# A change to a kernel

A Trainium2 kernel in Tile for eight cores. Each change is traced through the code before it is run; then its result is given, and at the end why.

## The inputs

From the reference program:

~~~python
D_MODEL = 1024
BATCH = 1
SEQ = 1024
DEPTH = 1
HEAD_DIM = 64
SB_HEADS = 8
DIFF_HEADS = 4
SB_WIDTH = SB_HEADS * HEAD_DIM
DIFF_QK_WIDTH = DIFF_HEADS * 2 * HEAD_DIM
DIFF_V_WIDTH = DIFF_HEADS * 2 * HEAD_DIM
N_BRANCHES = 2
IN_WIDTH = 3 * SB_WIDTH + 2 * DIFF_QK_WIDTH + DIFF_V_WIDTH + N_BRANCHES * D_MODEL
D_FF = 4 * D_MODEL
BLOCK_Q = 128
ROPE_THETA = 10000.0
LN_EPS = 1e-5
RMS_EPS = 1e-5
DEEPNORM_ALPHA = (2.0 * DEPTH) ** 0.25
DEEPNORM_BETA = (8.0 * DEPTH) ** -0.25
kernel_name = "hybrid_stickbreak_diffattn_gated_deepnorm"
_drawn_inputs = setup_float32
def setup_float32(seed: int = 0) -> dict:
    key = jax.random.key(0)
    ks = jax.random.split(key, 17)
    f32 = jnp.float32
    def dense(k, shape, fan_in, gain=1.0):
        return jax.random.normal(k, shape, f32) * (fan_in ** -0.5) * gain
    x = jax.random.normal(ks[0], (BATCH, SEQ, D_MODEL), f32)
    w_in = dense(ks[1], (DEPTH, D_MODEL, IN_WIDTH), D_MODEL)
    col_gain = np.ones((IN_WIDTH,), np.float32)
    col_gain[2 * SB_WIDTH:3 * SB_WIDTH] = DEEPNORM_BETA
    v_b_start = 3 * SB_WIDTH + 2 * DIFF_QK_WIDTH
    col_gain[v_b_start:v_b_start + DIFF_V_WIDTH] = DEEPNORM_BETA
    w_in = w_in * jnp.asarray(col_gain)
    w_branch_a = dense(ks[2], (DEPTH, SB_WIDTH, D_MODEL), SB_WIDTH, DEEPNORM_BETA)
    w_branch_b = dense(ks[3], (DEPTH, DIFF_V_WIDTH, D_MODEL), DIFF_V_WIDTH, DEEPNORM_BETA)
    w_out = dense(ks[4], (DEPTH, D_MODEL, D_MODEL), D_MODEL, DEEPNORM_BETA)
    lambda_q1 = 0.1 * jax.random.normal(ks[5], (DEPTH, HEAD_DIM), f32)
    lambda_k1 = 0.1 * jax.random.normal(ks[6], (DEPTH, HEAD_DIM), f32)
    lambda_q2 = 0.1 * jax.random.normal(ks[7], (DEPTH, HEAD_DIM), f32)
    lambda_k2 = 0.1 * jax.random.normal(ks[8], (DEPTH, HEAD_DIM), f32)
    subln_gain = 1.0 + 0.02 * jax.random.normal(ks[9], (DEPTH, 2 * HEAD_DIM), f32)
    ln1_gain = 1.0 + 0.02 * jax.random.normal(ks[10], (DEPTH, D_MODEL), f32)
    ln1_bias = 0.02 * jax.random.normal(ks[11], (DEPTH, D_MODEL), f32)
    w_ff1 = dense(ks[12], (DEPTH, D_MODEL, D_FF), D_MODEL, DEEPNORM_BETA)
    w_ff2 = dense(ks[13], (DEPTH, D_FF, D_MODEL), D_FF, DEEPNORM_BETA)
    ln2_gain = 1.0 + 0.02 * jax.random.normal(ks[14], (DEPTH, D_MODEL), f32)
    ln2_bias = 0.02 * jax.random.normal(ks[15], (DEPTH, D_MODEL), f32)
    return {"x": x, "w_in": w_in, "w_branch_a": w_branch_a, "w_branch_b": w_branch_b, "w_out": w_out,
            "lambda_q1": lambda_q1, "lambda_k1": lambda_k1, "lambda_q2": lambda_q2, "lambda_k2": lambda_k2,
            "subln_gain": subln_gain, "ln1_gain": ln1_gain, "ln1_bias": ln1_bias,
            "w_ff1": w_ff1, "w_ff2": w_ff2, "ln2_gain": ln2_gain, "ln2_bias": ln2_bias}
def setup_float32(seed=0):
    import zlib
    import numpy as np
    out = dict(_drawn_inputs(seed))
    spreads = {}
    factors = {'lambda_q1': 200.0,
     'lambda_k1': 5.066,
     'lambda_q2': 7.383,
     'lambda_k2': 8.0,
     'subln_gain': 27.045,
     'ln1_gain': 8.082,
     'ln1_bias': 7.798,
     'ln2_gain': 23.935,
     'ln2_bias': 23.699,
     'w_branch_a': 2.901}
    for name, (base, spread) in spreads.items():
        noise = np.random.default_rng([zlib.crc32(name.encode()), seed]).standard_normal(out[name].shape)
        drawn = base * np.exp(spread * noise) if base else spread * noise
        out[name] = __import__('jax').numpy.asarray(drawn.astype(out[name].dtype))
    for name, factor in factors.items():
        out[name] = (out[name] * factor).astype(out[name].dtype)
    return out
def setup_inputs():
    return {k: jnp.asarray(v).astype(jnp.bfloat16) for k, v in setup_float32(0).items()}
~~~

## The kernel

This version passes the check below.

~~~python
import math
import numpy as np
import ml_dtypes
from concourse import bass, mybir
from concourse.libnrt import CoreAddress, get_dma_mask_from_physical
from concourse.replica_groups import logical_to_physical_core_id
_ALL = ("core_a", "core_b", "hbm")
BF = mybir.dt.bfloat16
F32 = mybir.dt.float32
ACT = mybir.ActivationFunctionType
ALU = mybir.AluOpType
AX = mybir.AxisListType
ALPHA = 2.0 ** 0.25
EPS = 1e-5
LAM_INIT = 0.8 - 0.6 * math.exp(0.0)
NEG = -1.0e30
def input_shard_spec():
    return {}
def _route(arm, rank):
    phys = logical_to_physical_core_id(arm.logical - arm.logical % 8 + rank, arm.node_id_4)
    to = CoreAddress.from_physical(phys)
    return to.pnc, to.rid, get_dma_mask_from_physical(arm.pa.phys, phys)
def _arrivals(arm, ranks):
    first = arm.logical - arm.logical % 8
    masks = [get_dma_mask_from_physical(logical_to_physical_core_id(first + rank, arm.node_id_4), arm.pa.phys) for rank in ranks]
    return sum(bin(mask).count("1") for mask in masks)
def _consts():
    i = np.arange(128)
    ident = np.eye(128)
    k, q = i[:, None], i[None, :]
    m_incl = np.where(k <= q, 0.0, NEG)
    ntri = np.where(k >= q, -1.0, 0.0)
    nstr = np.where(k < q, -1.0, 0.0)
    perm = np.zeros((128, 128))
    for h in (0, 64):
        for m in range(32):
            perm[h + m + 32, h + m] = -1.0
            perm[h + m, h + m + 32] = 1.0
    mats = np.stack([ident, m_incl, ntri, nstr, perm], axis=1)
    inv = 10000.0 ** (-np.arange(0, 64, 2, dtype=np.float32) / np.float32(64))
    ang = np.arange(1024, dtype=np.float32)[None, :] * inv.astype(np.float32)[:, None]
    cos, sin = np.cos(ang), np.sin(ang)
    cs = np.stack([np.concatenate([cos, cos, cos, cos]), np.concatenate([sin, sin, sin, sin])], axis=1)
    cs[:64] *= 0.125
    return mats.astype(ml_dtypes.bfloat16), cs.astype(ml_dtypes.bfloat16)
class Tri:
    def __init__(self, tile):
        self.tile = tile
    def __getitem__(self, key):
        _, b, q = key
        at = 1024 * b - 64 * b * (b - 1) - 128 * b
        return self.tile[:, at + q.start:at + q.stop]
def kernel(tc, ins, outs):
    nc = tc.nc
    out = outs[0]
    groups = [list(range(8))]
    mats_np, cs_np = _consts()
    mats_d = nc.inline_tensor(mats_np, name="own_mats")
    cs_d = nc.inline_tensor(cs_np, name="own_cossin")
    x_d = ins["x"][0]
    win_d = ins["w_in"][0]
    pid_s = nc.sync.partition_id()
    pid_a = nc.scalar.partition_id()
    sync_dep = mybir.DependencyInfo(mybir.DependencyClass.Sync, mybir.DependencyReason.DATA)
    def kp(ap):
        return ap.rearrange("(t p) c -> p t c", p=128)
    bulk = []
    later = []
    def load(out, in_, after=None):
        d = nc.sync.dma_start(out=out, in_=in_)
        if after is not None:
            tc.add_manual_dep(d.ins, after.ins.name, sync_dep, reason="exchange first")
        if len(bulk) >= 3:
            tc.add_manual_dep(d.ins, bulk[-3].ins.name, sync_dep, reason="pace")
        bulk.append(d)
    def issue(n, after=None):
        for dst, src in later[:n]:
            load(dst, src, after)
            after = None
        del later[:n]
    with (
        tc.sbuf_pool(name="pers", bufs=1) as pers,
        tc.sbuf_pool(name="share", bufs=1) as share,
        tc.sbuf_pool(name="late", bufs=1) as late,
        tc.psum_pool(name="ps", bufs=1) as ps,
        tc.manual_schedule(engines={mybir.EngineType.PE, mybir.EngineType.Activation, mybir.EngineType.DVE, mybir.EngineType.SP, mybir.EngineType.Pool}),
    ):
        mats = pers.tile([128, 5, 128], BF, name="mats")
        ident = mats[:, 0, :]
        xrow = pers.tile([128, 1024], BF, name="xrow")
        wbra = share.tile([128, 4, 1024], BF, name="wbra", offset=0)
        wbrb = share.tile([128, 4, 1024], BF, name="wbrb", offset=8192)
        wout = share.tile([128, 8, 1024], BF, name="wout", offset=16384)
        wff1 = pers.tile([128, 8, 4096], BF, name="wff1")
        wff2a = pers.tile([128, 4, 1024], BF, name="wff2a")
        lnp = pers.tile([128, 4, 1024], BF, name="lnp")
        lncol = pers.tile([128, 2, 8], BF, name="lncol")
        lncol_f = pers.tile([128, 2, 8], F32, name="lncol_f")
        sublg = pers.tile([128, 1], BF, name="sublg")
        sublg_f = pers.tile([128, 1], F32, name="sublg_f")
        lam4 = pers.tile([128, 4, 64], BF, name="lam4")
        lamt = pers.tile([128, 8], F32, name="lamt")
        lamp = pers.tile([128, 2, 64], F32, name="lamp")
        mhalf = pers.tile([128, 4], F32, name="mhalf")
        nc.gpsimd.memset(mhalf[:], -0.5)
        epst = pers.tile([128, 1], F32, name="epst")
        nc.gpsimd.memset(epst[:], EPS)
        g_send = [pers.tile([128, 8, 128], BF, name=f"g_send{g}") for g in range(2)]
        g_recv = [pers.tile([128, 8, 128], BF, name=f"g_recv{g}") for g in range(2)]
        ya_send = pers.tile([128, 8, 64], BF, name="ya_send")
        ya_recv = pers.tile([128, 8, 64], BF, name="ya_recv")
        yd_send = pers.tile([128, 8, 128], BF, name="yd_send")
        yd_recv = pers.tile([128, 8, 128], BF, name="yd_recv")
        vd_recv = pers.tile([128, 8, 64], BF, name="vd_recv")
        xT = late.tile([128, 8, 1024], BF, name="xT", offset=0)
        wG = late.tile([128, 8, 256], BF, name="wG", offset=16384)
        coll_cm = tc.collective(replica_groups=groups, shared_outs=[g_recv[0][:], g_recv[1][:], yd_recv[:], ya_recv[:], vd_recv[:]], sems=5)
        coll = coll_cm.__enter__()
        def a2a(n, dst, src):
            inc = coll.remote_dma_broadcast_einops(dst[:], src[:], remote_sem=coll.sems[n], rearrange="R p S f -> S p R f")
            coll.wait_inc(coll.sems[n], inc, acquire=[dst[:]])
            return coll.last_trigger
        def mm(shape=(128, 512), dtype=F32):
            return ps.tile(list(shape), dtype, name="mm", tag="mm", bufs=6)
        def keep_warm(n, src=None):
            src = xrow[:, 0:512] if src is None else src
            spare = mm()
            for _ in range(n):
                nc.tensor.matmul(spare[:], src[:, 0:128], src, start=True, stop=True)
        with tc.sbuf_pool(name="ph1", bufs=1) as p1:
            wA = p1.tile([128, 8, 256], BF, name="wA")
            wV = p1.tile([128, 8, 128], BF, name="wV")
            vd_send = p1.tile([128, 8, 64], BF, name="vd_send")
            sq2 = p1.tile([128, 1024], BF, name="sq2")
            skA = p1.tile([128, 1024], BF, name="skA")
            kz = p1.tile([128, 1024], BF, name="kz")
            dq = p1.tile([128, 1024], BF, name="dq")
            dk = p1.tile([128, 1024], BF, name="dk")
            vv = p1.tile([128, 8, 193], BF, name="vv")
            cs = p1.tile([128, 2, 1024], BF, name="cs")
            draw = p1.tile([128, 1024], BF, name="draw")
            dt1 = p1.tile([128, 512], BF, name="dt1")
            dt2 = p1.tile([128, 512], BF, name="dt2")
            m2 = p1.tile([128, 2, 8], F32, name="m2")
            negmb = p1.tile([128, 8], BF, name="negmb")
            rl = p1.tile([128, 8], F32, name="rl")
            st = p1.tile([128, 16], F32, name="st")
            px_cm = tc.sbuf_pool(name="px", bufs=1)
            px = px_cm.__enter__()
            x_sb = px.tile([128, 8, 1024], BF, name="x_sb")
            nc.vector.memset(dt1[:], 0.0)
            keep_warm(6, dt1[:])
            nc.vector.memset(kz[64:128, :], 0.0)
            nc.gpsimd.memset(dq[64:128, :], 0.0)
            nc.gpsimd.memset(dk[64:128, :], 0.0)
            nc.gpsimd.memset(dk[64:65, :], 1.0)
            nc.vector.memset(vv[:, :, 192:193], 1.0)
            def wcol(pid, base, w):
                return kp(win_d[:, bass.ds(pid * w + base, w)])
            def xload(i):
                nc.sync.dma_start(out=x_sb[:, i, :], in_=x_d[i * 128:(i + 1) * 128, :])
            nc.scalar.dma_start(out=mats[:, 0:1, :], in_=mats_d[:, 0:1, :])
            nc.scalar.activation(out=rl[:, 0:1], in_=mhalf[:, 0:1], func=ACT.Softplus)
            for i in range(4):
                xload(i)
            nc.sync.dma_start(out=wA[:, :, 0:64], in_=wcol(pid_s, 0, 64))
            nc.sync.dma_start(out=wA[:, :, 64:128], in_=wcol(pid_s, 512, 64))
            xload(4)
            nc.sync.dma_start(out=wA[:, :, 128:192], in_=wcol(pid_s, 1536, 64))
            nc.sync.dma_start(out=wA[:, :, 192:256], in_=wcol(pid_s, 2048, 64))
            for i in range(5, 8):
                xload(i)
            nc.sync.dma_start(out=mats[:, 1:5, :], in_=mats_d[:, 1:5, :])
            nc.sync.dma_start(out=cs[:], in_=cs_d[:])
            nc.sync.dma_start(out=wV[:, :, 0:64], in_=wcol(pid_s, 1024, 64))
            nc.sync.dma_start(out=wV[:, :, 64:128], in_=wcol(pid_s, 2560, 64))
            nc.sync.dma_start(out=wG[:], in_=wcol(pid_s, 3072, 256))
            for n, nm in enumerate(("lambda_q1", "lambda_k1", "lambda_q2", "lambda_k2")):
                nc.sync.dma_start(out=lam4[:, n, :], in_=ins[nm][0:1, :].broadcast_to([128, 64]))
            nc.sync.dma_start(out=sublg[:], in_=ins["subln_gain"].rearrange("o d -> d o"))
            nc.sync.dma_start(out=lncol[:, 0, :], in_=ins["ln1_gain"][0].rearrange("(t p) -> p t", p=128))
            nc.sync.dma_start(out=lncol[:, 1, :], in_=ins["ln1_bias"][0].rearrange("(t p) -> p t", p=128))
            nc.sync.dma_start(out=xrow[:], in_=x_d[bass.ds(pid_s * 128, 128), :])
            wb, wa, wo, w1, w2 = (kp(ins[nm][0]) for nm in ("w_branch_b", "w_branch_a", "w_out", "w_ff1", "w_ff2"))
            for dst, src in ((wbrb, wb), (wbra, wa)):
                for c in range(2):
                    later.append((dst[:, 2 * c:2 * c + 2, :], src[:, 2 * c:2 * c + 2, :]))
            for c in range(4):
                later.append((wout[:, 2 * c:2 * c + 2, :], wo[:, 2 * c:2 * c + 2, :]))
            for c in range(16):
                later.append((wff1[:, :, c * 256:(c + 1) * 256], w1[:, :, c * 256:(c + 1) * 256]))
            for n, nm in enumerate(("ln1_gain", "ln1_bias", "ln2_gain", "ln2_bias")):
                later.append((lnp[:, n, :], ins[nm][0:1, :].broadcast_to([128, 1024])))
            for c in range(2):
                later.append((wff2a[:, 2 * c:2 * c + 2, :], w2[:, 2 * c:2 * c + 2, :]))
            issue(17)
            def xpose(i):
                tp = mm((128, 8, 128), BF)
                for t in range(8):
                    nc.tensor.transpose(tp[:, t, :], x_sb[:, i, t * 128:(t + 1) * 128], ident)
                cols = slice(i * 128, (i + 1) * 128)
                if i == 4:
                    nc.scalar.copy(out=xT[:, :, cols], in_=tp[:])
                elif i == 7:
                    nc.scalar.copy(out=xT[:, 0:4, cols], in_=tp[:, 0:4, :])
                    nc.vector.tensor_copy(out=xT[:, 4:8, cols], in_=tp[:, 4:8, :])
                else:
                    nc.vector.tensor_copy(out=xT[:, :, cols], in_=tp[:])
            def proj_s(h):
                hs = slice(h * 512, (h + 1) * 512)
                pa = mm()
                for t in range(8):
                    nc.tensor.matmul(pa[:], wA[:, t, 0:128], xT[:, t, hs], start=t == 0, stop=t == 7)
                nc.scalar.activation(out=sq2[0:64, hs], in_=pa[0:64, :], func=ACT.Copy, scale=0.125)
                nc.vector.tensor_copy(out=kz[0:64, hs], in_=pa[64:128, :])
                nc.vector.tensor_copy(out=sq2[64:128, hs], in_=sq2[0:64, hs])
            def key_steps(h):
                lo, hi = max(128, 512 * h), 512 * (h + 1)
                nc.vector.tensor_copy(out=skA[0:64, hi - 512:hi], in_=kz[0:64, hi - 512:hi])
                nc.vector.tensor_scalar(out=skA[64:128, lo - 128:hi - 128], in0=kz[0:64, lo:hi], scalar1=-1.0, scalar2=None, op0=ALU.mult)
            def proj_d(h):
                hs = slice(h * 512, (h + 1) * 512)
                pd = mm()
                for t in range(8):
                    nc.tensor.matmul(pd[:], wA[:, t, 128:256], xT[:, t, hs], start=t == 0, stop=t == 7)
                nc.scalar.copy(out=draw[:, hs], in_=pd[:])
            def rope(h):
                hs = slice(h * 512, (h + 1) * 512)
                pr = mm()
                nc.tensor.matmul(pr[:], mats[:, 4, :], draw[:, hs], start=True, stop=True)
                (nc.gpsimd if h == 0 else nc.vector).tensor_tensor(out=dt1[:], in0=draw[:, hs], in1=cs[:, 0, hs], op=ALU.mult)
                nc.vector.tensor_tensor(out=dt2[:], in0=pr[:], in1=cs[:, 1, hs], op=ALU.mult)
                nc.vector.tensor_tensor(out=dq[0:64, hs], in0=dt1[0:64, :], in1=dt2[0:64, :], op=ALU.add)
                nc.vector.tensor_tensor(out=dk[0:64, hs], in0=dt1[64:128, :], in1=dt2[64:128, :], op=ALU.add)
            def cols(b, h):
                return max(128 * b, 512 * h), 512 * (h + 1)
            def keep(block, op):
                nc.gpsimd.affine_select(out=block, in_=block, pattern=[[1, 128]], compare_op=op, fill=0.0, base=0, channel_multiplier=-1)
            def pass_a(b, h):
                lo, hi = cols(b, h)
                n = hi - lo
                z = mm()
                nc.tensor.matmul(z[:, 0:n], kz[:, 128 * b:128 * b + 128], sq2[:, lo:hi], start=True, stop=True)
                nc.scalar.activation(out=sp[:, b, lo:hi], in_=z[:, 0:n], func=ACT.Softplus)
                if lo == 128 * b:
                    keep(sp[:, b, lo:lo + 128], ALU.is_gt)
            def pass_1(i, c):
                n = min(512, 128 * (i + 1) - 512 * c)
                last = 512 * c + n == 128 * (i + 1)
                zz = mm()
                nc.tensor.matmul(zz[:, 0:n], dq[:, i * 128:(i + 1) * 128], dk[:, 512 * c:512 * c + n], start=True, stop=not last)
                if last:
                    nc.tensor.matmul(zz[:, n - 128:n], mats[:, 1, :], ident, start=False, stop=True)
                nc.vector.tensor_reduce(out=m2[:, c, i:i + 1], in_=zz[:, 0:n], axis=AX.X, op=ALU.max, negate=True)
            def rowmax_a(h):
                fs = slice(4 * h, 4 * h + 4)
                if h == 0:
                    nc.vector.tensor_copy(out=negmb[:, fs], in_=m2[:, 0, fs])
                else:
                    nc.vector.tensor_tensor(out=negmb[:, fs], in0=m2[:, 0, fs], in1=m2[:, 1, fs], op=ALU.min)
            def rowmax_b(h):
                mr = mm()
                for i in range(4):
                    nc.tensor.matmul(mr[64:65, i * 128:(i + 1) * 128], negmb[:, 4 * h + i:4 * h + i + 1], ident, start=True, stop=True, tile_position=(0, 64))
                nc.vector.tensor_copy(out=dq[64:65, h * 512:(h + 1) * 512], in_=mr[64:65, :])
            def values(i):
                pv = mm()
                for t in range(8):
                    nc.tensor.matmul(pv[:, 0:128], xT[:, t, i * 128:(i + 1) * 128], wV[:, t, :], start=t == 0, stop=t == 7)
                nc.vector.tensor_copy(out=vv[:, i, 0:128], in_=pv[:, 0:128])
            def trade_values():
                nc.vector.tensor_copy(out=vd_send[:], in_=vv[:, :, 64:128])
                got = set()
                for arm in tc.SwitchCoreId([mybir.EngineType.Pool]):
                    peer = arm.logical % 8 ^ 1
                    pnc, rid, mask = _route(arm, peer)
                    coll.remote_dma(vd_recv[:], vd_send[:], remote_sem=coll.sems[4], pid=pnc, routing_id=rid, dma_engine_mask=mask)
                    got.add(_arrivals(arm, [peer]))
                (inc,) = got
                coll.wait_inc(coll.sems[4], inc, acquire=[vd_recv[:]])
            P = [ps.tile([128, 512], F32, name=f"P{h}", tag=f"acc{h}", bufs=1) for h in range(2)]
            def chain(b, h):
                lo, hi = cols(b, h)
                base = 512 * h
                diag = lo == 128 * b
                first = diag and hi - lo == 128
                if not first:
                    plo, _ = cols(b + 1, h)
                    nc.tensor.matmul(P[h][:, plo - base:512], mats[:, 3, :], sp[:, b + 1, plo:hi], start=False, stop=False, skip_group_check=True)
                    nc.tensor.matmul(P[h][:, plo - base:512], skA[:, 128 * b:128 * b + 128], sq2[:, plo:hi], start=False, stop=True, skip_group_check=True)
                if diag:
                    nc.tensor.matmul(P[h][:, lo - base:lo - base + 128], kz[:, 128 * b:128 * b + 128], sq2[:, lo:lo + 128], start=first, stop=False, skip_group_check=True)
                nc.tensor.matmul(P[h][:, lo - base:512], mats[:, 2, :], sp[:, b, lo:hi], start=False, stop=True, skip_group_check=True)
                nc.scalar.activation(out=aT[:, b, lo:hi], in_=P[h][:, lo - base:512], func=ACT.Exp)
                if diag:
                    keep(aT[:, b, lo:lo + 128], ALU.is_gt)
            def pass_2(b, h):
                lo, hi = cols(b, h)
                n = hi - lo
                z = mm()
                nc.tensor.matmul(z[:, 0:n], dk[:, 128 * b:128 * b + 128], dq[:, lo:hi], start=True, stop=True)
                nc.scalar.activation(out=pT[:, b, lo:hi], in_=z[:, 0:n], func=ACT.Exp)
                if lo == 128 * b:
                    keep(pT[:, b, lo:lo + 128], ALU.is_ge)
            def av_d(i):
                po = mm()
                for b in range(i + 1):
                    nc.tensor.matmul(po[:, 0:129], pT[:, b, i * 128:(i + 1) * 128], vv[:, b, 64:193], start=b == 0, stop=b == i)
                nc.vector.reciprocal(out=rl[:, i:i + 1], in_=po[:, 128:129])
                return nc.vector.tensor_scalar(out=yd_send[:, i, :], in0=po[:, 0:128], scalar1=rl[:, i:i + 1], scalar2=None, op0=ALU.mult)
            def av_s(h):
                po = mm((128, 4, 64))
                for j in range(4):
                    i = 4 * h + j
                    for b in range(i + 1):
                        nc.tensor.matmul(po[:, j, :], aT[:, b, i * 128:(i + 1) * 128], vv[:, b, 0:64], start=b == 0, stop=b == i)
                nc.scalar.copy(out=ya_send[:, 4 * h:4 * h + 4, :], in_=po[:])
            def gate_pieces(g, h, k):
                hs = slice(h * 512, (h + 1) * 512)
                held = {}
                def piece(t0):
                    if t0 == 0:
                        held["p"] = mm()
                    pg = held["p"]
                    for t in range(t0, t0 + k):
                        nc.tensor.matmul(pg[:], wG[:, t, g * 128:(g + 1) * 128], xT[:, t, hs], start=t == 0, stop=t == 7)
                    if t0 + k == 8:
                        gt = p1.tile([128, 512], F32, name="gt", tag="draw")
                        nc.scalar.activation(out=gt[:], in_=pg[:], func=ACT.Tanh, scale=0.5)
                        return nc.vector.tensor_scalar(out=g_send[g][:, 4 * h:4 * h + 4, :], in0=gt[:].rearrange("p (s f) -> p s f", s=4), scalar1=0.5, scalar2=0.5, op0=ALU.mult, op1=ALU.add)
                return [lambda t0=t0: piece(t0) for t0 in range(0, 8, k)]
            for i in range(4):
                xpose(i)
            proj_s(0)
            xpose(4)
            proj_d(0)
            for i in range(5, 8):
                xpose(i)
            px_cm.__exit__(None, None, None)
            p1b_cm = tc.sbuf_pool(name="p1b", bufs=1, reuse_waits="tile")
            p1b = p1b_cm.__enter__()
            sp, aT, pT = (Tri(p1b.tile([128, 4608], BF, name=nm)) for nm in ("sp", "aT", "pT"))
            for b in (3, 2, 1, 0):
                pass_a(b, 0)
            rope(0)
            proj_s(1)
            proj_d(1)
            key_steps(0)
            pass_a(7, 1)
            pass_a(6, 1)
            pass_a(5, 1)
            pass_1(0, 0)
            pass_a(4, 1)
            rope(1)
            pass_1(1, 0)
            pass_a(3, 1)
            key_steps(1)
            values(0)
            pass_1(2, 0)
            pass_a(2, 1)
            pass_1(3, 0)
            rowmax_a(0)
            pass_a(1, 1)
            values(1)
            pass_a(0, 1)
            pass_1(4, 0)
            pass_1(4, 1)
            values(2)
            rowmax_b(0)
            chain(7, 1)
            values(3)
            pass_1(5, 0)
            chain(6, 1)
            chain(3, 0)
            values(4)
            pass_1(5, 1)
            chain(5, 1)
            chain(2, 0)
            values(5)
            pass_2(0, 0)
            pass_1(6, 0)
            chain(4, 1)
            values(6)
            pass_1(6, 1)
            pass_2(1, 0)
            chain(1, 0)
            pass_1(7, 0)
            chain(3, 1)
            values(7)
            pass_1(7, 1)
            trade_values()
            chain(0, 0)
            pass_2(2, 0)
            gp = gate_pieces(0, 0, 2) + gate_pieces(0, 1, 2)
            chain(2, 1)
            rowmax_a(1)
            nc.vector.tensor_tensor(out=lamp[:], in0=lam4[:, 0:4:2, :], in1=lam4[:, 1:4:2, :], op=ALU.mult)
            nc.vector.tensor_reduce(out=lamt[:, 0:2], in_=lamp[:], axis=AX.X, op=ALU.add)
            nc.vector.tensor_copy(out=sublg_f[:], in_=sublg[:])
            nc.vector.tensor_copy(out=lncol_f[:], in_=lncol[:])
            pass_2(3, 0)
            gp[0]()
            nc.gpsimd.tensor_scalar(out=xrow[:], in0=xrow[:], scalar1=ALPHA, scalar2=None, op0=ALU.mult)
            rowmax_b(1)
            chain(1, 1)
            nc.scalar.activation(out=lamt[:, 2:4], in_=lamt[:, 0:2], func=ACT.Exp)
            av_s(0)
            pass_2(0, 1)
            pass_2(1, 1)
            chain(0, 1)
            nc.vector.tensor_tensor(out=lamt[:, 4:5], in0=lamt[:, 2:3], in1=lamt[:, 3:4], op=ALU.subtract)
            nc.vector.tensor_scalar(out=lamt[:, 5:6], in0=lamt[:, 4:5], scalar1=LAM_INIT, scalar2=-1.0, op0=ALU.add, op1=ALU.mult)
            nlam = lamt[:, 5:6]
            pass_2(2, 1)
            gp[1]()
            pass_2(3, 1)
            nc.vector.tensor_copy(out=vv[:, :, 128:192], in_=vd_recv[:])
            av_d(0)
            av_d(1)
            pass_2(4, 1)
            gp[2]()
            av_s(1)
            a2a(3, ya_recv, ya_send)
            pass_2(5, 1)
            pass_2(6, 1)
            pass_2(7, 1)
            av_d(2)
            av_d(3)
            gp[3]()
            for i in range(4, 8):
                last = av_d(i)
            a2a(2, yd_recv, yd_send)
            issue(3, last)
            for f in gp[4:]:
                f()
            a2a(0, g_recv[0], g_send[0])
            yy = p1.tile([128, 2, 4, 128], F32, name="yy", tag="cs")
            y, ysq = yy[:, 0], yy[:, 1]
            yn = p1.tile([128, 4, 128], BF, name="yn", tag="dt1")
            ybT = p1.tile([128, 4, 128], BF, name="ybT", tag="dt2")
            yaT = p1.tile([128, 8, 128], BF, name="yaT", tag="sq2")
            for c in (0, 64):
                nc.vector.scalar_tensor_tensor(out=y[:, :, c:c + 64], in0=yd_recv[:, 1:8:2, 64 - c:128 - c], scalar=nlam, in1=yd_recv[:, 0:8:2, c:c + 64], op0=ALU.mult, op1=ALU.add)
            nc.vector.tensor_tensor(out=ysq, in0=y, in1=y, op=ALU.mult)
            nc.vector.tensor_reduce(out=st[:, 0:4], in_=ysq, axis=AX.X, op=ALU.add)
            nc.vector.tensor_scalar(out=st[:, 4:8], in0=st[:, 0:4], scalar1=1.0 / 128, scalar2=EPS, op0=ALU.mult, op1=ALU.add)
            nc.gpsimd.tensor_tensor(out=st[:, 8:12], in0=st[:, 4:8], in1=mhalf[:], op=ALU.pow)
            gate_pieces(1, 0, 8)[0]()
            tpa = mm((128, 8, 128), BF)
            yar = ya_recv[:].rearrange("p r f -> p (r f)")
            for hh in range(4):
                nc.tensor.transpose(tpa[:, hh, :], yar[:, hh * 128:(hh + 1) * 128], ident)
            nc.scalar.copy(out=yaT[:, 0:4, :], in_=tpa[:, 0:4, :])
            for hh in range(4):
                nc.vector.tensor_scalar(out=yn[:, hh, :], in0=y[:, hh, :], scalar1=st[:, 8 + hh:9 + hh], scalar2=None, op0=ALU.mult)
            last = gate_pieces(1, 1, 8)[0]()
            a2a(1, g_recv[1], g_send[1])
            issue(len(later), last)
            p1b_cm.__exit__(None, None, None)
            def yb_turn():
                tpb = mm((128, 8, 128), BF)
                for hh in range(4):
                    nc.tensor.transpose(tpb[:, hh, :], yn[:, hh, :], ident)
                nc.vector.tensor_scalar(out=ybT[:], in0=tpb[:, 0:4, :], scalar1=sublg_f[:, 0:1], scalar2=1.0 - LAM_INIT, op0=ALU.mult, op1=ALU.mult)
            mT = late.tile([128, 8, 128], BF, name="mT", offset=16384)
            pAB = {}
            for nm, w, yT in (("A", wbra, yaT), ("B", wbrb, ybT)):
                for dd in range(2):
                    if (nm, dd) == ("A", 1):
                        yb_turn()
                    pp = mm((128, 4, 128))
                    pAB[nm, dd] = pp
                    for j in range(4):
                        dcol = slice((2 * j + dd) * 128, (2 * j + dd + 1) * 128)
                        for e in range(4):
                            nc.tensor.matmul(pp[:, j, :], w[:, e, dcol], yT[:, e, :], start=e == 0, stop=e == 3)
            def row_banks():
                halves = [ps.tile([128, 512], F32, name=f"rows{n}", tag=f"acc{n}", bufs=1) for n in range(2)]
                return [(halves[0], 0, 512), (halves[1][:, 0:256], 512, 256), (mm((128, 256)), 768, 256)]
            pm = row_banks()
            for pp, lo, n in pm:
                nc.tensor.matmul(pp[:, 0:n], ident, xrow[:, lo:lo + n], start=True, stop=False)
            tA = [late.tile([128, 4, 128], BF, name=f"tA{dd}", offset=12288 + 2048 * dd) for dd in range(2)]
            tB = [late.tile([128, 4, 128], BF, name=f"tB{dd}", offset=13312 + 2048 * dd) for dd in range(2)]
            for dd in range(2):
                nc.vector.tensor_tensor(out=tA[dd][:], in0=pAB["A", dd][:], in1=g_recv[dd][:, 0:4, :], op=ALU.mult)
            for dd in range(2):
                nc.vector.tensor_tensor(out=tB[dd][:], in0=pAB["B", dd][:], in1=g_recv[dd][:, 4:8, :], op=ALU.mult)
                nc.vector.tensor_tensor(out=mT[:, 4 * dd:4 * dd + 4, :], in0=tA[dd][:], in1=tB[dd][:], op=ALU.add)
        coll_cm.__exit__(None, None, None)
        with tc.sbuf_pool(name="ph2", bufs=1, reuse_waits="tile") as p2:
            wff2b = p2.tile([128, 20, 1024], BF, name="wff2b")
            for c in range(10):
                load(wff2b[:, 2 * c:2 * c + 2, :], w2[:, 4 + 2 * c:6 + 2 * c, :])
            def rstd(mv, between=lambda: None):
                nc.scalar.activation(out=mv[:, 3:4], in_=mv[:, 1:2], func=ACT.Sqrt, bias=epst[:])
                between()
                nc.vector.reciprocal(out=mv[:, 2:3], in_=mv[:, 3:4])
                nc.vector.scalar_tensor_tensor(out=mv[:, 3:4], in0=mv[:, 0:1], scalar=-1.0, in1=mv[:, 2:3], op0=ALU.mult, op1=ALU.mult)
            def normed_back(dst, banks, mv):
                for pp, lo, n in banks[1:]:
                    nc.scalar.activation(out=dst[:, lo - 512:lo - 512 + n], in_=pp[:, 0:n], func=ACT.Identity, bias=mv[:, 3:4], scale=mv[:, 2:3])
            bs1 = p2.tile([128, 4, 6], F32, name="bs1")
            nc.scalar.activation(out=bs1[:, 0, 0:1], in_=epst[:], func=ACT.Sqrt)
            def bank_stats(bs, banks):
                for q, (k, h) in enumerate(((0, 0), (0, 256), (1, 0), (2, 0))):
                    nc.vector.bn_stats(out=bs[:, q, :], in_=banks[k][0][:, h:h + 256])
            for dd in range(2):
                for pp, lo, n in pm:
                    for j in range(4):
                        nc.tensor.matmul(pp[:, 0:n], mT[:, 4 * dd + j, :], wout[:, 2 * j + dd, lo:lo + n], start=False, stop=dd == 1 and j == 3)
            bank_stats(bs1, pm)
            keep_warm(7)
            mv1 = p2.tile([128, 4], F32, name="mv1")
            nc.vector.bn_aggr(out=mv1[:, 0:2], in_=bs1[:].rearrange("p a b -> p (a b)"))
            rstd(mv1)
            xhat = late.tile([128, 1024], BF, name="xhat", offset=18432)
            nc.vector.tensor_scalar(out=xhat[:, 0:512], in0=pm[0][0][:], scalar1=mv1[:, 0:1], scalar2=mv1[:, 2:3], op0=ALU.subtract, op1=ALU.mult)
            normed_back(xhat[:, 512:1024], pm, mv1)
            x1T = late.tile([128, 8, 128], BF, name="x1T", offset=8192)
            for ts in ((0, 1, 2, 3), (4, 5, 6), (7,)):
                tpx = mm((128, 4, 128), BF)
                for j, t in enumerate(ts):
                    nc.tensor.transpose(tpx[:, j, :], xhat[:, t * 128:(t + 1) * 128], ident)
                for j, t in enumerate(ts):
                    if t in (4, 5, 6):
                        nc.scalar.activation(out=x1T[:, t, :], in_=tpx[:, j, :], func=ACT.Identity, scale=lncol_f[:, 0, t:t + 1], bias=lncol_f[:, 1, t:t + 1])
                    else:
                        nc.vector.tensor_scalar(out=x1T[:, t, :], in0=tpx[:, j, :], scalar1=lncol_f[:, 0, t:t + 1], scalar2=lncol_f[:, 1, t:t + 1], op0=ALU.mult, op1=ALU.add)
            xa2 = late.tile([128, 1024], BF, name="xa2", offset=10240)
            wff2c = share.tile([128, 8, 1024], BF, name="wff2c", offset=16384)
            for c in range(4):
                load(wff2c[:, 2 * c:2 * c + 2, :], w2[:, 24 + 2 * c:26 + 2 * c, :])
            hT = late.tile([128, 32, 128], BF, name="hT", offset=0)
            def squared_relu(ph, f, n):
                hr = p2.tile([128, 4, 128], BF, name="hr", tag="hr", bufs=2)
                nc.scalar.activation(out=hr[:, 0:n, :], in_=ph, func=ACT.Relu)
                nc.vector.tensor_tensor(out=hT[:, f:f + n, :], in0=hr[:, 0:n, :], in1=ph, op=ALU.mult)
            first = [mm((128, 1, 128)), mm((128, 1, 128))] + [ps.tile([128, 1, 128], F32, name=f"first{n}", tag=f"acc{n}", bufs=1) for n in range(2)]
            for t in (0, 4, 1, 5, 2, 3, 6, 7):
                for f in range(4):
                    nc.tensor.matmul(first[f][:, 0, :], wff1[:, t, f * 128:(f + 1) * 128], x1T[:, t, :], start=t == 0, stop=t == 7)
            for f in range(4):
                squared_relu(first[f][:], f, 1)
            for c in range(1, 8):
                ph = mm((128, 4, 128))
                for j in range(4):
                    f = 4 * c + j
                    for t in range(8):
                        nc.tensor.matmul(ph[:, j, :], wff1[:, t, f * 128:(f + 1) * 128], x1T[:, t, :], start=t == 0, stop=t == 7)
                squared_relu(ph[:], 4 * c, 4)
                if c in (1, 2):
                    nc.scalar.activation(out=lnp[:, c - 1, :], in_=lnp[:, c - 1, :], func=ACT.Copy, scale=ALPHA)
                if c == 4:
                    nc.vector.tensor_tensor(out=xa2[:], in0=xhat[:], in1=lnp[:, 0, :], op=ALU.mult)
                if c == 5:
                    nc.vector.tensor_tensor(out=xa2[:], in0=xa2[:], in1=lnp[:, 1, :], op=ALU.add)
            bs2 = p2.tile([128, 4, 6], F32, name="bs2")
            pf = row_banks()
            for f0, f1 in ((0, 8), (8, 16), (16, 24), (24, 32)):
                for pp, lo, n in pf:
                    for f in range(f0, f1):
                        w = wff2a[:, f, lo:lo + n] if f < 4 else wff2b[:, f - 4, lo:lo + n] if f < 24 else wff2c[:, f - 24, lo:lo + n]
                        nc.tensor.matmul(pp[:, 0:n], hT[:, f, :], w, start=f == 0, stop=f == 31)
                        if f == 24:
                            nc.tensor.matmul(pp[:, 0:n], ident, xa2[:, lo:lo + n], start=False, stop=False)
            bank_stats(bs2, pf)
            mv2 = p2.tile([128, 4], F32, name="mv2")
            t0 = p2.tile([128, 512], F32, name="t0")
            xh2 = p2.tile([128, 512], BF, name="xh2")
            parts = ((0, 256), (256, 512), (512, 1024))
            o_mine = [p2.tile([128, hi - lo], BF, name=f"o_mine{lo}") for lo, hi in parts]
            nc.vector.bn_aggr(out=mv2[:, 0:2], in_=bs2[:].rearrange("p a b -> p (a b)"))
            def gained(lo, hi):
                nc.vector.scalar_tensor_tensor(out=t0[:, lo:hi], in0=pf[0][0][:, lo:hi], scalar=mv2[:, 0:1], in1=lnp[:, 2, lo:hi], op0=ALU.subtract, op1=ALU.mult)
            def scaled(k, lo, hi):
                nc.vector.scalar_tensor_tensor(out=o_mine[k][:], in0=t0[:, lo:hi], scalar=mv2[:, 2:3], in1=lnp[:, 3, lo:hi], op0=ALU.mult, op1=ALU.add)
            rstd(mv2, lambda: gained(0, 256))
            normed_back(xh2, pf, mv2)
            scaled(0, 0, 256)
            gained(256, 512)
            scaled(1, 256, 512)
            nc.vector.tensor_tensor(out=xh2[:], in0=xh2[:], in1=lnp[:, 2, 512:1024], op=ALU.mult)
            nc.vector.tensor_tensor(out=o_mine[2][:], in0=xh2[:], in1=lnp[:, 3, 512:1024], op=ALU.add)
            o_all = [share.tile([128, 8, hi - lo], BF, name=f"o_all{lo}", offset=16 * lo) for lo, hi in parts]
            sides = ((1, 2, 3), (4, 5, 6, 7))
            with tc.collective(replica_groups=groups, shared_outs=[o[:] for o in o_all], sems=6) as cc:
                for arm in tc.SwitchCoreId([mybir.EngineType.Pool]):
                    rank = arm.logical % 8
                    if rank:
                        pnc, rid, mask = _route(arm, 0)
                        for k in range(3):
                            cc.remote_dma(o_all[k][:, rank, :], o_mine[k][:], remote_sem=cc.sems[2 * k + rank // 4], pid=pnc, routing_id=rid, dma_engine_mask=mask)
                    else:
                        cc.wait_entry_barrier(synchronizes=[o[:] for o in o_all])
                        for k in range(3):
                            for side, ranks in enumerate(sides):
                                cc.wait_inc(cc.sems[2 * k + side], _arrivals(arm, ranks), acquire=[o_all[k][:, ranks[0]:ranks[-1] + 1, :]])
            with tc.If(pid_s == 0):
                for k, (lo, hi) in enumerate(parts):
                    nc.sync.dma_start(out=out[0, 0:128, lo:hi], in_=o_mine[k][:])
                for k, (lo, hi) in enumerate(parts):
                    for ranks in sides:
                        r0, r1 = ranks[0], ranks[-1] + 1
                        nc.sync.dma_start(out=out[0, 128 * r0:128 * r1, lo:hi].rearrange("(r p) f -> p r f", p=128), in_=o_all[k][:, r0:r1, :])
~~~

## The check

Each version is built for the chip and then run in the instruction-level simulator with its race detector on. The run must end, and the outputs must be finite and agree with the reference within bounds. A version can fail by a data race, a semaphore race, a deadlock, NaN or inf, wrong values, a read of memory that it has not written, or a refusal by the build. The simulator fills memory that was never written with NaN and refuses most reads of bytes that still belong to an earlier tile. Tile gives a tile its slot at its first write; tiles of one tag take their slots in the order in which the code first writes them, while other ready work may be reordered; a deadlock over slots is found when the kernel is built.

## Change 1, to the kernel above

~~~diff
--- before.py
+++ after.py
@@ -145,9 +145,6 @@
             negmb = p1.tile([128, 8], BF, name="negmb")
             rl = p1.tile([128, 8], F32, name="rl")
             st = p1.tile([128, 16], F32, name="st")
-            px_cm = tc.sbuf_pool(name="px", bufs=1)
-            px = px_cm.__enter__()
-            x_sb = px.tile([128, 8, 1024], BF, name="x_sb")
             nc.vector.memset(dt1[:], 0.0)
             keep_warm(6, dt1[:])
             nc.vector.memset(kz[64:128, :], 0.0)
@@ -157,19 +154,18 @@
             nc.vector.memset(vv[:, :, 192:193], 1.0)
             def wcol(pid, base, w):
                 return kp(win_d[:, bass.ds(pid * w + base, w)])
-            def xload(i):
-                nc.sync.dma_start(out=x_sb[:, i, :], in_=x_d[i * 128:(i + 1) * 128, :])
+            def xload(i, n):
+                nc.sync.dma_start_transpose(out=xT[:, :, i * 128:(i + n) * 128], in_=x_d[i * 128:(i + n) * 128, :])
             nc.scalar.dma_start(out=mats[:, 0:1, :], in_=mats_d[:, 0:1, :])
             nc.scalar.activation(out=rl[:, 0:1], in_=mhalf[:, 0:1], func=ACT.Softplus)
-            for i in range(4):
-                xload(i)
-            nc.sync.dma_start(out=wA[:, :, 0:64], in_=wcol(pid_s, 0, 64))
-            nc.sync.dma_start(out=wA[:, :, 64:128], in_=wcol(pid_s, 512, 64))
-            xload(4)
-            nc.sync.dma_start(out=wA[:, :, 128:192], in_=wcol(pid_s, 1536, 64))
-            nc.sync.dma_start(out=wA[:, :, 192:256], in_=wcol(pid_s, 2048, 64))
-            for i in range(5, 8):
-                xload(i)
+            def wload(n, base):
+                nc.sync.dma_start(out=wA[:, :, 64 * n:64 * n + 64], in_=wcol(pid_s, base, 64))
+            wload(0, 0)
+            wload(1, 512)
+            xload(0, 4)
+            wload(2, 1536)
+            wload(3, 2048)
+            xload(4, 4)
             nc.sync.dma_start(out=mats[:, 1:5, :], in_=mats_d[:, 1:5, :])
             nc.sync.dma_start(out=cs[:], in_=cs_d[:])
             nc.sync.dma_start(out=wV[:, :, 0:64], in_=wcol(pid_s, 1024, 64))
@@ -194,18 +190,6 @@
             for c in range(2):
                 later.append((wff2a[:, 2 * c:2 * c + 2, :], w2[:, 2 * c:2 * c + 2, :]))
             issue(17)
-            def xpose(i):
-                tp = mm((128, 8, 128), BF)
-                for t in range(8):
-                    nc.tensor.transpose(tp[:, t, :], x_sb[:, i, t * 128:(t + 1) * 128], ident)
-                cols = slice(i * 128, (i + 1) * 128)
-                if i == 4:
-                    nc.scalar.copy(out=xT[:, :, cols], in_=tp[:])
-                elif i == 7:
-                    nc.scalar.copy(out=xT[:, 0:4, cols], in_=tp[:, 0:4, :])
-                    nc.vector.tensor_copy(out=xT[:, 4:8, cols], in_=tp[:, 4:8, :])
-                else:
-                    nc.vector.tensor_copy(out=xT[:, :, cols], in_=tp[:])
             def proj_s(h):
                 hs = slice(h * 512, (h + 1) * 512)
                 pa = mm()
@@ -329,14 +313,8 @@
                         nc.scalar.activation(out=gt[:], in_=pg[:], func=ACT.Tanh, scale=0.5)
                         return nc.vector.tensor_scalar(out=g_send[g][:, 4 * h:4 * h + 4, :], in0=gt[:].rearrange("p (s f) -> p s f", s=4), scalar1=0.5, scalar2=0.5, op0=ALU.mult, op1=ALU.add)
                 return [lambda t0=t0: piece(t0) for t0 in range(0, 8, k)]
-            for i in range(4):
-                xpose(i)
             proj_s(0)
-            xpose(4)
             proj_d(0)
-            for i in range(5, 8):
-                xpose(i)
-            px_cm.__exit__(None, None, None)
             p1b_cm = tc.sbuf_pool(name="p1b", bufs=1, reuse_waits="tile")
             p1b = p1b_cm.__enter__()
             sp, aT, pT = (Tri(p1b.tile([128, 4608], BF, name=nm)) for nm in ("sp", "aT", "pT"))
~~~

### Trace

**Step 1. The diff in order.**
- Hunk 1 drops the pool `px` and its tile `x_sb` (16 KiB per partition).
- Hunk 2 redefines `xload(i, n)` as `nc.sync.dma_start_transpose` from `x_d` rows straight into `xT[:, :, i*128:(i+n)*128]`. It adds `wload`, and reorders the SP queue to wA 0, wA 1, transpose 0..511, wA 2, wA 3, transpose 512..1023.
- Hunk 3 deletes `xpose`, that is, one `mm` tile, eight PE transposes and one or two copies per block.
- Hunk 4 deletes the eight `xpose` calls and the close of `px`. `proj_s(0)` and `proj_d(0)` now follow directly.

**Step 2. Hunk 1: space.** In the old code `px` closes before `p1b` opens. `p1b` holds three tiles of 4608 x 2 = 9216 bytes, 27648 in all, against 16384 for `x_sb`. The peak inside `ph1` is therefore set by `p1b` and does not grow. `x_sb` has no reader left, since its only readers were in `xpose`. The waits that go with it are those of `p1b` on the bytes of `x_sb`; with no earlier tile of `px` there, nothing is owed.

**Step 3. Hunk 2: do the two transposes cover xT with the right values?** The old `xpose(i)` put x[i*128+c, t*128+p] at xT[p, t, i*128+c]. The new first call has `in_` of [512, 1024] and `out` of [128, 8, 512]. The transpose of the input is [1024, 512]; its row r = t*128 + p falls at partition p, block t when the blocks of 128 are taken in order, which is the old layout. The second call, `xload(4, 4)`, reads rows 512..1023 and writes columns 512..1023. Together they write 8 x 1024 elements in each of 128 partitions, so every element is written once. The builder's order for a three-dimensional output is not printed; the natural tiling is the one above.

**Step 4. Is the transpose legal?** The Trainium skill's page on DMA demands HWDGE, a destination in SBUF, a 2-byte dtype, a partition dimension that is a multiple of 16 and 32-byte alignment. `nc.sync` is HWDGE. `xT` is SBUF in BF. x comes in as bfloat16 from `setup_inputs`. 512, 1024 and 128 are multiples of 16. `xT` sits at offset 0 of `late`; the second call starts 1024 bytes into each 2048-byte block, a multiple of 32 relative to that base. The pool's absolute base is not printed, although Tile pads SBUF tiles to 32-byte units. No cast or accumulate is asked for.

**Step 5. Who waits for the data?** `proj_s(0)` reads `wA[:, t, 0:128]` and `xT[:, t, 0:512]`. Their writers are wload 0, wload 1 and the first transpose. `proj_d(0)` needs wloads 2 and 3 as well, and `proj_s(1)` needs the second transpose. Every one is an ordinary tile write followed by a tile read, so Tile derives the semaphore wait from the access history; `manual_schedule` fixes engine order rather than removing those dependencies. `values(0)`, `values(7)` and the gate pieces read `xT` later still. The order of the queue is not relied on anywhere.

**Step 6. Late tiles over xT.** `tA` starts at offset 12288 in `late`, inside the 16384 bytes of `xT`. `x1T`, `xa2` and `hT` overlap it as well. Their writes must follow the last PE reads of `xT`, in the gate pieces, and those readers follow the transposes. `wG` begins at 16384, exactly where `xT` ends, so the transposes do not reach it.

**Step 7. Two transposing streams?** The skill's DMA page says that transposes in flight from different streams corrupt each other. Both calls come from SP. The one ACT DMA is the plain load of `mats[:, 0:1, :]`, and Pool issues remote DMAs and no gather with transpose. There is one stream, and plain loads beside it need nothing.

**Step 8. Transposes against remote traffic.** The collective is entered before the transposes are traced, so its entry signals may be near them. Could a cycle of cores close? The skill's page on hangs requires a core that sends a remote write while it transposes, in both of its conditions. Tile serializes transposes against remote-DMA sends, so a core's own sends stay apart from its transposes. A faster peer's values may arrive while a slow core still transposes, yet that core is not sending, and the chain is cut there. `trade_values` sends `vd_send`, which needs `values(7)`, which needs the second transpose: that order holds by data alone. Can the added edges lock up? The edges run entry signal, transposes, projections, sends. The transposes depend on no arrival, so no circle forms.

**Step 9. Hunks 3 and 4: the PSUM slots.** Eight `mm` tiles vanish from a tag of six slots, so later tiles may take other slots. `keep_warm`'s tile is followed by `pa` of `proj_s(0)`. Distances between later tiles are unchanged, including the long-held `pg` of `gate_pieces`, since no allocation after `proj_d(0)` was removed. Do the written-bits suffer from a different previous owner? In `pa`, `pd` and `zz` the first matmul carries `start=True` and clears the bank. `P[0]` and `P[1]` live under their own tags. `mr` writes only row 64 and reads only `mr[64:65, :]`. No reader depends on an earlier slot's content.

**Step 10. Neighbours and names.** The PE now goes from warm-up matmuls on `dt1`, written by the memset, to `proj_s(0)`. `ident` is next needed by `pass_1` and is still loaded on ACT. `mats[:, 1:5]` and `cs` are loaded after the transposes and remain ordered by Tile for `rope` and `chain`. The `i`-only form of `xload` has no remaining call, and `xpose` none either.

**Step 11. Weighing.** No race, missing writer or circular wait is found. The riskiest new access is the transpose into the strided `xT[:, :, i * 128:(i + n) * 128]`: a refusal or different block order by the builder would show at once as H or F. The shapes, dtype and issuing engine meet the stated rules, and the tracked reads `xT[:, t, hs]` close its ordering. The forecast is that the version should pass.

Verdict before the run: it passes the check (chance of passing: 71 in 100).

### Result

The version failed with a data race.

~~~text
   bass_rust.RaceCondition: Serialization hazard on a cycle of cores: each core sends the next a remote DMA, all can be in flight at once, and on each core one crossbar transpose can be in flight together with the DMA that arrives and the one it sends.
   core 0 > core 1: I-143 (complete once core 1's semaphore $255 >= 12); core 1's transpose I-182 (complete once core 1's semaphore $117 >= 16)
   core 1 > core 0: I-143 (complete once core 0's semaphore $255 >= 8); core 0's transpose I-182 (complete once core 0's semaphore $117 >= 16)
~~~

## Trying a fix

The message pairs I-143, a remote write counted on $255, with transpose I-182, done at $117 >= 16. I-143 is likely a ready signal from `coll_cm.__enter__()`: it is numbered before the transposes, and `trade_values` sends only after `values(7)`. I-143's completion shows only on the receiver: core 1's $255 >= 12, and core 0's $255 >= 8 for the reverse send. Cores 0 and 1 can each transpose while one write leaves and the other arrives. Step 8 left the entry signals out of its cycle. The changed `xload`, called after entry, sets this off. Each core must finish both transposes before it signals. Moving the transposes keeps the pool nesting.

~~~diff
--- before.py
+++ after.py
@@ -115,4 +115,9 @@
         xT = late.tile([128, 8, 1024], BF, name="xT", offset=0)
         wG = late.tile([128, 8, 256], BF, name="wG", offset=16384)
+        def xload(i, n):
+            nc.sync.dma_start_transpose(out=xT[:, :, i * 128:(i + n) * 128], in_=x_d[i * 128:(i + n) * 128, :])
+        xload(0, 4)
+        xload(4, 4)
+        nc.gpsimd.tensor_copy(out=vd_recv[:, :, 0:8], in_=xT[:, :, 0:1024:128])
         coll_cm = tc.collective(replica_groups=groups, shared_outs=[g_recv[0][:], g_recv[1][:], yd_recv[:], ya_recv[:], vd_recv[:]], sems=5)
         coll = coll_cm.__enter__()
@@ -155,6 +160,4 @@
             def wcol(pid, base, w):
                 return kp(win_d[:, bass.ds(pid * w + base, w)])
-            def xload(i, n):
-                nc.sync.dma_start_transpose(out=xT[:, :, i * 128:(i + n) * 128], in_=x_d[i * 128:(i + n) * 128, :])
             nc.scalar.dma_start(out=mats[:, 0:1, :], in_=mats_d[:, 0:1, :])
             nc.scalar.activation(out=rl[:, 0:1], in_=mhalf[:, 0:1], func=ACT.Softplus)
@@ -163,8 +166,6 @@
             wload(0, 0)
             wload(1, 512)
-            xload(0, 4)
             wload(2, 1536)
             wload(3, 2048)
-            xload(4, 4)
             nc.sync.dma_start(out=mats[:, 1:5, :], in_=mats_d[:, 1:5, :])
             nc.sync.dma_start(out=cs[:], in_=cs_d[:])
~~~

The Pool copy reads a column of every 128-column group in all eight blocks of `xT`, so it waits for both transposes. It writes `vd_recv`, a shared output, so the ready signals follow it, and no core sends while it transposes. Peers overwrite `vd_recv` only after the signal. No new tile is added and no transpose waits on an arrival. The remaining risks are signals that ignore the copy and the untested block order of the transpose; passing is more likely. Chance of passing: 80 in 100.

The patched version passed the check.

The pass fits entry signals held behind both transposes, with all DMA transposes kept: a cure, not run on a chip. The Pool copy was not tested alone. Given up is overlap: the `wA` loads queue behind both transposes, and Pool's `dq` and `dk` memsets wait for them. "Each core must finish both transposes before it signals" is stricter than the rule: a cycle of cores is cut as soon as one core in it keeps its transposes apart from either the write it sends or the one that arrives. Doing so on every core cuts every cycle of cores.

## Why change 1 failed

The deciding rule is in the message and in the Trainium skill's page on debugging hangs: remote writes that only raise a semaphore count too, and a cycle of cores closes where each core's transpose can overlap the write it sends and the one that arrives. A core that signals only after its own transposes cuts it.

A chip could be harmed: that page, as a working model, gives a hard DMA hang there, not corrupted bytes (not run). The passing kernel entered the collective at the same place, but its transposes ran on the PE through `xpose`, with no crossbar.

The trace in hindsight. Step 8 went wrong. It named the entry signals and the cycle, then relied on "Tile serializes transposes against remote-DMA sends, so a core's own sends stay apart". That was taken to cover a signal traced earlier, which the message contradicts. Its chain "The edges run entry signal, transposes" was assumed in the same way.

The printed order showed the risk: `coll_cm.__enter__()` stands above `xload(0, 4)` and `xload(4, 4)`, and no printed line makes the transposes wait for the peer to receive the signal. The data order found for `trade_values` protects only the later sends. In the patched version both calls stand above the entry, and a Pool read of `xT` stands between.

Step 9 gave a false reason: `xpose(5)` to `xpose(7)` were allocated after `proj_d(0)` and were removed. The spacing among the tiles that remain after them is still unchanged, so its conclusion stands. Step 11's riskiest access, the strided output, was not the fault.

To carry over. When a change brings in crossbar DMA transposes in a multi-core kernel, check every remote write that can be in flight beside them, a collective's entry signals included. An entry traced before the transposes does not show that its signals have landed at the peers.
